# Two-layer trunk with dilated attention, gated linear attention and convolutional feed-forward

A Trainium2 kernel in Tile, and a series of changes to it. Each change is traced through the code, then its result is given.

The kernel keeps the 256-token activation transposed in `x_all` as eight slices of 128 rows and runs an attention layer, a feed-forward block, a gated linear attention layer and a second feed-forward block, with modulated norms before each. Most weights are loaded through four `raw` slots, split into `hi` and `lo` F32R parts in the three-slot tags `whi` and `wlo`, and multiplied by `mm3` as three accumulating matmuls. PSUM is shared by three tags: "p" with two banks, "s" and "t" with three each. The relative-position bias is built once in `rows`, stored to the DRAM tile `rows_d`, and read back by `load_bias` for each head pair with overlapping access patterns. The framework's dependency tracking orders writers, readers and slot releases; the code holds no explicit semaphores.

## The inputs

The reference program's inputs, by name, type and shape:

~~~text
x: float32 [1, 256, 1024]
c: float32 [1, 1024]
w_in_a: float32 [1, 1024, 9216]
w_out_a: float32 [1, 1024, 1024]
rel_bias: float32 [32, 48]
w_in_b: float32 [1, 1024, 3088]
w_gate_b: float32 [1, 16, 512]
b_gate_b: float32 [1, 512]
gnorm_b: float32 [1, 256]
w_out_b: float32 [1, 1024, 1024]
norm_mix: float32 [2, 1024]
norm_ffn: float32 [2, 1024]
w_ada: float32 [2, 1024, 6144]
b_ada: float32 [2, 6144]
w_up: float32 [2, 1024, 5632]
conv_w: float32 [2, 3, 5632]
conv_b: float32 [2, 5632]
w_down: float32 [2, 2816, 1024]
norm_final: float32 [1024]
~~~

## The kernel

This version passes the check below.

~~~python
import math
from contextlib import ExitStack
import numpy as np
import concourse.bass as bass
import concourse.tile as tile
from concourse import mybir
from concourse.masks import make_identity
from concourse._compat import with_exitstack
F32 = mybir.dt.float32
EXP_LN = "natural_log_exp_and_others"
F32R = mybir.dt.float32r
U32 = mybir.dt.uint32
AF = mybir.ActivationFunctionType
ALU = mybir.AluOpType
P = 128
D = 1024
T = 256
KT = D // P
E = 64
NPAIR = 8
NG = 3
FF = 2816
NFF = FF // P
NH_B = 4
CH = 64
EPS = 1e-6
NEG = -1e30
CONFIGS = ((128, 1), (512, 4), (2048, 16))
N_BUCKETS = 32
MAX_DISTANCE = 2048
ROWS = ((0, 512), (2, 256), (1, 256))
NROW = 1024
BCOLS = 2 * P + T + 1
C_BADA = 0
C_NMIX = C_BADA + 96
C_NFFN = C_NMIX + 16
C_NFIN = C_NFFN + 16
C_CW = C_NFIN + 8
C_CB = C_CW + 2 * 3 * 44
C_BG = C_CB + 2 * 44
C_GN = C_BG + 4
C_END = C_GN + 2
ADA_ORDER = [x for kt in range(KT) for x in ((0, kt), (1, kt))]
ADA_ORDER += [(2, kt) for kt in range(KT)]
ADA_ORDER += [x for kt in range(KT) for x in ((3, kt), (4, kt))]
ADA_ORDER += [(5, kt) for kt in range(KT)]
@with_exitstack
def trunk(ctx: ExitStack, tc: tile.TileContext, I, out):
    nc = tc.nc
    PSUM = bass.MemoryType.PSUM
    const = ctx.enter_context(tc.tile_pool(name="const", bufs=1))
    state = ctx.enter_context(tc.tile_pool(name="state", bufs=1))
    wraw = ctx.enter_context(tc.tile_pool(name="wraw", bufs=4))
    wspl = ctx.enter_context(tc.tile_pool(name="wspl", bufs=3))
    tmp = ctx.enter_context(tc.tile_pool(name="tmp", bufs=3))
    psum = ctx.enter_context(tc.tile_pool(name="psum", bufs=2, space=PSUM))
    dram = ctx.enter_context(tc.tile_pool(name="dram", bufs=1, space=bass.MemoryType.DRAM))
    cycle = iter("pstpstst" * 1000)
    def bank(name="ps", tag=None):
        tag = tag or next(cycle)
        return psum.tile([P, 512], F32, tag=tag, name=name, bufs={"p": 2, "s": 3, "t": 3}[tag])
    mm = nc.tensor.matmul
    def exp_ln_after(last):
        with tc.issue_after(last.ins):
            nc.scalar.preload_act_table_set(EXP_LN)
    c_row = wspl.tile([P, 2048], F32, tag="whi", name="c_row")
    nc.sync.dma_start(c_row[:1, :D], I["c"])
    x_all = state.tile([P, KT, T], F32, name="x_all")
    x = [x_all[:, kt, :] for kt in range(KT)]
    for i in range(2):
        nc.sync.dma_start(x_all[:, 4 * i : 4 * i + 4, :], I["xT"][:, 4 * i : 4 * i + 4, :])
    small = const.tile([P, C_END], F32, name="small")
    nc.sync.dma_start(small, I["small"])
    def col(at):
        return small[:, at : at + 1]
    ones_row = const.tile([1, P], F32, name="ones_row")
    nc.vector.memset(ones_row, 1.0)
    ones_d = const.tile([P, P], F32, name="ones_d")
    nc.vector.memset(ones_d, 1.0 / D)
    ones_v = const.tile([P, P], F32, name="ones_v")
    nc.vector.memset(ones_v, 1.0 / 256)
    eps = const.tile([P, 1], F32, name="eps")
    nc.vector.memset(eps, EPS)
    ident = const.tile([P, P], F32, name="ident")
    make_identity(nc, ident)
    c_bc = const.tile([P, D], F32, name="c_bc")
    for n in range(2):
        ps = bank("cb", "t")
        mm(ps, ones_row, c_row[:1, 512 * n : 512 * n + 512], start=True, stop=True)
        silu = nc.scalar.activation(c_bc[:, 512 * n : 512 * n + 512], ps, AF.Silu)
    exp_ln_after(silu)
    mod = {}
    def ada_chunk(l, n, engines="vv"):
        raw = wraw.tile([P, 2048], F32, tag="raw", name="ada_raw")
        nc.sync.dma_start(raw, I["w_ada"][l, n])
        for s in range(2):
            piece, kt = ADA_ORDER[2 * n + s]
            dot = tmp.tile([P, 1], F32, tag="dot", name="dot", bufs=4)
            w = raw[:, D * s : D * s + D]
            if engines[s] == "v":
                nc.vector.tensor_tensor_reduce(
                    w, w, c_bc, op0=ALU.mult, op1=ALU.add, scale=1.0, scalar=0.0, accum_out=dot,
                )
            else:
                nc.gpsimd.tensor_tensor(w, w, c_bc, op=ALU.mult)
                nc.scalar.activation(w, w, AF.Identity, accum_out=dot)
            m = state.tile([P, 1], F32, tag=f"mod{l}{piece}{kt}", name="mod")
            b = col(C_BADA + 48 * l + 8 * piece + kt)
            if piece in (1, 4):
                g = col((C_NMIX if piece == 1 else C_NFFN) + 8 * l + kt)
                sc = tmp.tile([P, 1], F32, tag="sc", name="sc", bufs=4)
                nc.vector.tensor_scalar(sc, dot, b, 1.0, op0=ALU.add, op1=ALU.add)
                nc.vector.tensor_tensor(m, sc, g, op=ALU.mult)
            else:
                nc.vector.tensor_tensor(m, dot, b, op=ALU.add)
            mod[l, piece, kt] = m
    def split(src, n, pool=True):
        raw = wraw.tile([P, 2048], F32, tag="raw", name="raw")
        nc.sync.dma_start(raw[:, :n], src)
        hi = wspl.tile([P, 2048], F32R, tag="whi", name="whi")
        lo = wspl.tile([P, 2048], F32R, tag="wlo", name="wlo")
        for i in range(0, n, n // 2):
            c = slice(i, i + n // 2)
            nc.scalar.copy(hi[:, c], raw[:, c])
        cuts = [0, n // 2, n] if not pool else [0, 3 * n // 8, 3 * n // 4, n]
        for i, (a, b) in enumerate(zip(cuts, cuts[1:])):
            eng = nc.gpsimd if i == 2 else nc.vector
            eng.tensor_tensor(lo[:, a:b], raw[:, a:b], hi[:, a:b].bitcast(F32), op=ALU.subtract)
        return hi, lo
    def mm3(ps, a, b, start, stop):
        mm(ps, a[0], b[0], start=start, stop=False)
        mm(ps, a[0], b[1], start=False, stop=False)
        mm(ps, a[1], b[0], start=False, stop=stop)
    def hpart(name, dt, n=KT):
        return [state.tile([P, T], dt, tag=f"{name}{k}", name=name) for k in range(n)]
    def rstd_of(squares, ones, tag=None):
        ps = bank("ms", tag)
        for i, sq in enumerate(squares):
            mm(ps[:, :T], ones, sq, start=(i == 0), stop=(i == len(squares) - 1))
        ln = tmp.tile([P, T], F32, tag="ln", name="ln", bufs=2)
        nc.scalar.activation(ln, ps[:, :T], AF.Ln, bias=eps[:, 0:1])
        r = tmp.tile([P, T], F32, tag="rstd", name="rstd", bufs=2)
        nc.scalar.activation(r, ln, AF.Exp, scale=-0.5)
        return r
    sums = {}
    def add_square(kt):
        sq = tmp.tile([P, T], F32, tag="sq", name="sq")
        nc.scalar.activation(sq, x[kt], AF.Square)
        if kt in (0, KT - 1):
            sums[kt > 0] = sq
        else:
            acc = tmp.tile([P, T], F32, tag="sqacc", name="sqacc")
            nc.vector.tensor_tensor(acc, sums[0], sq, op=ALU.add)
            sums[0] = acc
    h_hi, h_lo = hpart("hhi", F32R), hpart("hlo", F32R)
    def by_residue(ap):
        return ap.rearrange("p (i r) -> p r i", r=2)
    def in_order(ap):
        return ap.rearrange("p (r i) -> p i r", r=2)
    def grouped(ap):
        return ap.rearrange("p (r i) -> p r i", r=2)
    def normed(l, sub, squares=None):
        r = rstd_of(squares or [sums[0], sums[1]], ones_d)
        for kt in range(KT):
            xr = tmp.tile([P, T], F32, tag="xr", name="xr")
            a, sh = mod[l, 3 * sub + 1, kt], mod[l, 3 * sub, kt]
            nc.vector.scalar_tensor_tensor(xr, x[kt], a[:, 0:1], r, op0=ALU.mult, op1=ALU.mult)
            src, hi, lo = xr[:, :], h_hi[kt][:, :], h_lo[kt][:, :]
            if (l, sub) == (0, 0):
                src, hi, lo = by_residue(src), grouped(hi), grouped(lo)
            nc.scalar.activation(hi, src, AF.Identity, bias=sh[:, 0:1])
            nc.vector.scalar_tensor_tensor(
                lo, src, sh[:, 0:1], hi.bitcast(F32), op0=ALU.add, op1=ALU.subtract
            )
        return [(h_hi[kt], h_lo[kt]) for kt in range(KT)]
    def residual(l, sub, kt, ps):
        g = mod[l, 3 * sub + 2, kt]
        nc.vector.scalar_tensor_tensor(x[kt], ps, g[:, 0:1], x[kt], op0=ALU.mult, op1=ALU.add)
    def parts(w, at, n=P):
        return w[0][:, at : at + n], w[1][:, at : at + n]
    tab = const.tile([33, 48], F32, name="tab")
    nc.sync.dma_start(tab[:32, :], I["rel_bias"])
    nc.vector.memset(tab[32:33, :], 1.0)
    oh = wspl.tile([P, 2048], F32, tag="whi", name="oh")
    nc.sync.dma_start(oh[:33, :NROW], I["onehot"])
    rows = wspl.tile([P, 2048], F32, tag="wlo", name="rows")
    at = 0
    for g, n in ROWS:
        ps = bank("rows", "s")
        c = slice(at, at + n)
        mm(ps[:16, :n], tab[:, 16 * g : 16 * g + 16], oh[:33, c], start=True, stop=True)
        nc.vector.tensor_copy(rows[:16, c], ps[:16, :n])
        at += n
    rows_d = dram.tile([16, NROW], F32, name="rows_d")
    at_pool = tc.tile_pool(name="att", bufs=2)
    att = at_pool.__enter__()
    def load_bias(u):
        b = att.tile([P, 2, BCOLS], F32, tag="bias", name="bias")
        r = rows_d[:, :]
        for hh in range(2):
            at = r.offset + (2 * u + hh) * NROW
            src = bass.AP(r.tensor, at, [[2, P], [1, T + 1]])
            nc.sync.dma_start(b[:, hh, 2 * P :], src)
            src = bass.AP(r.tensor, at + 512, [[1, P], [256, 2], [1, P]])
            nc.sync.dma_start(b[:, hh, 0 : 2 * P].rearrange("p (g x) -> p g x", g=2), src)
        return b
    squares = []
    for kt in range(KT):
        sq = att.tile([P, T], F32, tag=f"ohi{kt}", name="sq", bufs=1)
        nc.vector.tensor_tensor(sq, x[kt], x[kt], op=ALU.mult)
        squares.append(sq)
    w0 = []
    for kt in range(KT):
        ada_chunk(0, kt, "pv" if kt else "vv")
        w0.append(split(I["w0"][kt], 15 * P, pool=False))
        if kt == 2:
            nc.sync.dma_start(rows_d, rows[:16, :NROW])
    h = normed(0, 0, squares=squares)
    o_hi, o_lo = [], []
    rest = [(0, n) for n in range(8, 24)] + [(1, n) for n in range(24)]
    def next_ada():
        if rest:
            ada_chunk(*rest.pop(0))
    def attend(u, q, k, v, bias):
        p_t = []
        for hh in range(2):
            e = slice(E * hh, E * hh + E)
            p = att.tile([P, 2, 512], F32, tag="prob", name="prob")
            m = tmp.tile([P, 8], F32, tag="m", name="m")
            b = bias[:, hh, :]
            for n in range(2):
                s = bank("s", "s")
                mm(s[:, 0:T], q[0][e, P * n : P * n + P], k[0][e, :], start=True, stop=True)
                for g in (1, 2):
                    c = slice(P * n, P * n + P)
                    mm(s[:, P * g + P : P * g + 2 * P], q[g][e, c], k[g][e, c], start=True, stop=True)
                first = BCOLS - 2 + n
                back = bass.AP(b.tensor, b.offset + first, [b.ap[0], [T - 1 - first, 2], [-1, T]])
                nc.vector.tensor_tensor_reduce(
                    p[:, n, :].rearrange("p (a b) -> p a b", a=2), s.rearrange("p (a b) -> p a b", a=2), back,
                    op0=ALU.add, op1=ALU.max, scale=1.0, scalar=-3e38, accum_out=m[:, n : n + 1],
                )
            nc.vector.tensor_scalar(m[:, 2:4], m[:, 0:2], -1.0, None, op0=ALU.mult)
            for n in range(2):
                nc.scalar.activation(p[:, n, :], p[:, n, :], AF.Exp, bias=m[:, 2 + n : 3 + n],
                                     accum_out=m[:, 4 + n : 5 + n])
            nc.vector.reciprocal(m[:, 6:8], m[:, 4:6])
            dg = att.tile([P, 2, P], F32, tag="dg", name="dg")
            for n in range(2):
                nc.vector.tensor_scalar(dg[:, n, :], ident, m[:, 6 + n : 7 + n], None, op0=ALU.mult)
            pt = att.tile([P, 2, 512], F32, tag="pt", name="pt")
            for n in range(2):
                t = bank("t", "t")
                for j in range(2):
                    keys = by_residue(p[:, j, 0:T])[:, n, :]
                    mm(t[:, P * j : P * j + P], keys, dg[:, j, :], start=True, stop=True)
                for g in (1, 2):
                    mm(t[:, P * g + P : P * g + 2 * P], p[:, n, P * g + P : P * g + 2 * P], dg[:, n, :],
                       start=True, stop=True)
                (nc.vector.tensor_copy if n else nc.scalar.copy)(pt[:, n, :], t)
            p_t.append(pt)
        po = bank("po", "t")
        for n in range(2):
            for hh in range(2):
                mm(po[E * hh : E * hh + E, :T], v[n][:, E * hh : E * hh + E], p_t[hh][:, n, 0:T],
                   start=(n == 0), stop=False)
        for n in range(2):
            for g in (1, 2):
                for hh in range(2):
                    mm(po[E * hh : E * hh + E, P * n : P * n + P],
                       v[n][:, P * g + E * hh : P * g + E * hh + E],
                       p_t[hh][:, n, P * g + P : P * g + 2 * P], start=False, stop=(n == 1 and g == 2))
        hi = att.tile([P, T], F32R, tag=f"ohi{u}", name="ohi", bufs=1)
        lo = att.tile([P, T], F32R, tag=f"olo{u}", name="olo", bufs=1)
        src, hv, lv = in_order(po[:, :T]), *(z.rearrange("p (i r) -> p i r", r=2) for z in (hi, lo))
        nc.scalar.copy(hv, src)
        nc.vector.tensor_tensor(lv, src, hv.bitcast(F32), op=ALU.subtract)
        o_hi.append(hi)
        o_lo.append(lo)
    def evacuate(q, k, g, pq, pk):
        nc.scalar.mul(q[g], pq, 0.125)
        if g == 0:
            nc.vector.tensor_copy(k[g].rearrange("p (i r) -> p i r", r=2), in_order(pk))
        else:
            nc.vector.tensor_copy(k[g], pk)
    for u in range(NPAIR):
        bias = load_bias(u)
        q = [att.tile([P, T], F32, tag=f"q{g}", name="q") for g in range(NG)]
        k = [att.tile([P, T], F32, tag=f"k{g}", name="k") for g in range(NG)]
        v = [att.tile([P, NG * P], F32, tag=f"v{t}", name="v") for t in range(2)]
        if u == 0:
            b0 = [bank("pqk", tg) for tg in "ssspp"]
            pqk = [b[:, T * i : T * i + T] for b in b0[:3] for i in range(2)]
            pv = b0[3:]
            b1 = [bank("pqk", "t") for _ in range(3)]
            pqk1 = [b[:, T * i : T * i + T] for b in b1 for i in range(2)]
            for kt in range(KT):
                s, e = kt == 0, kt == KT - 1
                for i in range(2 * NG):
                    mm3(pqk[i][:, :T], parts(w0[kt], P * i), h[kt], s and i % 2 == 0, e and i % 2 == 1)
                wv = parts(w0[kt], 6 * P, NG * P)
                for t in range(2):
                    ht = [y[:, P * t : P * t + P] for y in h[kt]]
                    mm3(pv[t][:, : NG * P], ht, wv, s, e)
                for i in range(2 * NG):
                    mm3(pqk1[i], parts(w0[kt], 9 * P + P * i), h[kt], s and i % 2 == 0, e and i % 2 == 1)
        if u < 2:
            for g in range(NG):
                evacuate(q, k, g, (pqk, pqk1)[u][2 * g], (pqk, pqk1)[u][2 * g + 1])
        else:
            for g in range(NG):
                w = split(I["wqk"][u - 2, g], 2048)
                pqk = bank("pqk", "p")
                pq, pk = pqk[:, :T], pqk[:, T:]
                for kt in range(KT):
                    s, e = kt == 0, kt == KT - 1
                    mm3(pq[:, :T], parts(w, 2 * P * kt), h[kt], s, False)
                    mm3(pk[:, :T], parts(w, 2 * P * kt + P), h[kt], False, e)
                evacuate(q, k, g, pq, pk)
        if u > 0:
            pv = [bank("pv", "p") for _ in range(2)]
            for half in range(2):
                w = split(I["wv"][u - 1, half], 1536)
                for k4 in range(4):
                    kt = 4 * half + k4
                    wv = parts(w, 384 * k4, 384)
                    for t in range(2):
                        ht = [y[:, P * t : P * t + P] for y in h[kt]]
                        mm3(pv[t][:, :384], ht, wv, kt == 0, kt == KT - 1)
        nc.scalar.copy(v[0], pv[0][:, :384])
        nc.vector.tensor_copy(v[1], pv[1][:, :384])
        attend(u, q, k, v, bias)
        if 0 < u < NPAIR - 1:
            for n in range(3):
                next_ada()
    o = list(zip(o_hi, o_lo))
    def project(src, o, l, sub):
        for n in range(4):
            w = split(src[n], 2048)
            ps = bank("py", "ppst"[n])
            order = [(kt, i) for kt in range(KT) for i in range(2)]
            if n == 3:
                order.sort(key=lambda x: x[1])
            for kt, i in order:
                mm3(ps[:, T * i : T * i + T], parts(w, 2 * P * kt + P * i), o[kt],
                    (kt, i) == order[0], (kt, i) == order[-1])
            for i in range(2):
                residual(l, sub, 2 * n + i, ps[:, T * i : T * i + T])
                add_square(2 * n + i)
    project(I["w_out_a"], o, 0, 0)
    at_pool.__exit__(None, None, None)
    def ffn(l):
        h = normed(l, 1)
        with tc.tile_pool(name=f"ffn{l}", bufs=2) as pool:
            g_hi = [pool.tile([P, T], F32R, tag=f"ghi{i}", name="ghi", bufs=1) for i in range(NFF)]
            g_lo = [pool.tile([P, T], F32R, tag=f"glo{i}", name="glo", bufs=1) for i in range(NFF)]
            for i in range(NFF):
                w = split(I["w_up"][l, i], 2048)
                pab = bank("pab")
                pu = [pab[:, :T], pab[:, T:]]
                for kt in range(KT):
                    for s in range(2):
                        mm3(pu[s][:, :T], parts(w, 2 * P * kt + P * s), h[kt], kt == 0 and s == 0, kt == KT - 1 and s == 1)
                ab = []
                for s in range(2):
                    f = i + NFF * s
                    cw = [col(C_CW + 132 * l + 44 * j + f) for j in range(3)]
                    r = pool.tile([P, T], F32, tag=f"r{s}", name="r")
                    u = pu[s]
                    nc.scalar.activation(r, u[:, :T], AF.Identity, scale=cw[2], bias=col(C_CB + 44 * l + f))
                    nc.vector.scalar_tensor_tensor(r[:, 1:T], u[:, 0 : T - 1], cw[1], r[:, 1:T],
                                                   op0=ALU.mult, op1=ALU.add)
                    nc.vector.scalar_tensor_tensor(r[:, 2:T], u[:, 0 : T - 2], cw[0], r[:, 2:T],
                                                   op0=ALU.mult, op1=ALU.add)
                    ab.append(r)
                sa = pool.tile([P, T], F32, tag="sa", name="sa")
                silu = nc.scalar.activation(sa, ab[0], AF.Silu)
                g32 = pool.tile([P, T], F32, tag="g32", name="g32")
                nc.vector.tensor_tensor(g32, sa, ab[1], op=ALU.mult)
                nc.scalar.copy(g_hi[i], g32)
                nc.vector.tensor_tensor(g_lo[i], g32, g_hi[i].bitcast(F32), op=ALU.subtract)
                if i % (3, 5)[l] == 2 and i < 20:
                    next_ada()
            exp_ln_after(silu)
            for f2 in range(0, KT, 2):
                pd = [bank("pd") for _ in range(2)]
                for half, f in ((0, 0), (0, 1), (1, 0), (1, 1)):
                    w = split(I["w_down"][l, f2 + f, half], 11 * P)
                    for j in range(11):
                        i = 11 * half + j
                        mm3(pd[f][:, :T], parts(w, P * j), (g_hi[i], g_lo[i]), i == 0, i == NFF - 1)
                for f in range(2):
                    residual(l, 1, f2 + f, pd[f][:, :T])
                    add_square(f2 + f)
                    if l == 0 and f2 < 6:
                        next_ada()
    ffn(0)
    gl_pool = tc.tile_pool(name="gla", bufs=1)
    gla = gl_pool.__enter__()
    def gt(shape, name, dt=F32, bufs=1, tag=None):
        return gla.tile(shape, dt, tag=tag or name, name=name, bufs=bufs)
    nbg = gt([P, NH_B], "nbg")
    nc.vector.tensor_scalar(nbg, small[:, C_BG : C_BG + 4], -1.0, None, op0=ALU.mult)
    keep = gt([P, NH_B * T], "keep", tag="D")
    nc.gpsimd.memset(keep, 1.0)
    nc.gpsimd.memset(keep.rearrange("p (n c) -> p n c", c=CH)[:, :, 0:1], 0.0)
    h = normed(1, 0)
    causal = gt([P, P], "causal")
    nc.sync.dma_start(causal, I["causal"])
    w_gl = split(I["w_glr"], 7 * 16 + P)
    w_g = gt([16, 512], "w_g")
    nc.sync.dma_start(w_g, I["w_gate"])
    ps = bank("glr")
    for kt in range(KT):
        mm3(ps[:, :T], parts(w_gl, 16 * kt), h[kt], kt == 0, kt == KT - 1)
    glr = gt([16, T], "glr")
    nc.vector.tensor_copy(glr, ps[:16, :T])
    nz = gt([P, NH_B * T], "nz", tag="A")
    for hd in range(NH_B):
        ps = bank("z")
        mm(ps[:, :T], w_g[:, P * hd : P * hd + P], glr, start=True, stop=True)
        nc.scalar.activation(nz[:, T * hd : T * hd + T], ps[:, :T], AF.Identity,
                             scale=-1.0, bias=nbg[:, hd : hd + 1])
    ea = gt([P, NH_B * T], "ea", tag="B")
    nc.scalar.activation(ea, nz, AF.Abs)
    nc.scalar.activation(ea, ea, AF.Exp, scale=-1.0)
    nc.scalar.activation(ea, ea, AF.Ln, bias=1.0)
    sp = gt([P, NH_B * T], "sp", tag="C")
    nc.vector.scalar_tensor_tensor(sp, nz, 0.0, ea, op0=ALU.max, op1=ALU.add)
    cs = gt([P, NH_B * T], "cs")
    nc.vector.tensor_tensor_scan(cs, keep, sp, 0.0, op0=ALU.mult, op1=ALU.add)
    cs3 = cs.rearrange("p (n c) -> p n c", c=CH)
    last = cs3[:, :, CH - 1 : CH]
    e_q, e_k, e_d = (gt([P, NH_B * T], n, tag=t) for n, t in (("e_q", "A"), ("e_k", "B"), ("e_d", "D")))
    nc.scalar.activation(e_q, cs, AF.Exp, scale=-1.0 / 16)
    nc.scalar.activation(e_k, cs, AF.Exp, scale=1.0 / 16)
    dl = gt([P, NH_B * T], "dl", tag="C")
    nc.vector.tensor_tensor(dl.rearrange("p (n c) -> p n c", c=CH), cs3,
                            last.to_broadcast([P, NH_B * 4, CH]), op=ALU.subtract)
    nc.scalar.activation(e_d, dl, AF.Exp, scale=1.0 / 16)
    dec = gt([P, NH_B * 4], "dec")
    nc.scalar.activation(dec, last.rearrange("p n c -> p (n c)"), AF.Exp, scale=-1.0 / 16)
    pv = [[bank("pv", tg) for _ in range(2)] for tg in "ps"]
    for n in range(4):
        w = split(I["w_v_b"][n], 2048)
        if n:
            next_ada()
        for i in range(2):
            kt = 2 * n + i
            for t in range(2):
                ht = [y[:, P * t : P * t + P] for y in h[kt]]
                for s in range(2):
                    mm3(pv[t][s], ht, parts(w, D * i + 512 * s, 512), kt == 0, kt == KT - 1)
    v = [gt([P, D], f"v{t}") for t in range(2)]
    for t in range(2):
        nc.scalar.copy(v[t][:, 0:512], pv[t][0])
        nc.vector.tensor_copy(v[t][:, 512:D], pv[t][1])
    s_r = []
    for n in range(4):
        w = split(I["w_r_b"][n], 2048)
        pr = bank("pr")
        for kt in range(KT):
            for s in range(2):
                mm3(pr[:, T * s : T * s + T], parts(w, 2 * P * kt + P * s), h[kt],
                    kt == 0 and s == 0, kt == KT - 1 and s == 1)
        r = gt([P, 2, T], f"sr{n}")
        next_ada()
        silu = nc.scalar.activation(r, pr.rearrange("p (a b) -> p a b", a=2), AF.Silu)
        s_r.append(r)
    exp_ln_after(silu)
    o = []
    for hd in range(NH_B):
        w = split(I["w_qk_b"][hd], 2048)
        pqk = bank("pqk", "p")
        pq, pk = pqk[:, :T], pqk[:, T:]
        for kt in range(KT):
            mm3(pq, parts(w, 2 * P * kt), h[kt], kt == 0, False)
            mm3(pk, parts(w, 2 * P * kt + P), h[kt], False, kt == KT - 1)
        c = slice(T * hd, T * hd + T)
        q_t, k_t, k_d = (gt([P, T], nm, bufs=2) for nm in ("q_t", "k_t", "k_d"))
        nc.vector.scalar_tensor_tensor(q_t, pq, P ** -0.5, e_q[:, c], op0=ALU.mult, op1=ALU.mult)
        nc.vector.tensor_tensor(k_t, pk, e_k[:, c], op=ALU.mult)
        nc.vector.tensor_tensor(k_d, pk, e_d[:, c], op=ALU.mult)
        a_t = []
        ps = bank("a", "s")
        for t in range(2):
            c = slice(P * t, P * t + P)
            mm(ps[:, c], k_t[:, c], q_t[:, c], start=True, stop=True)
            a = gt([P, P], f"a{t}", bufs=2)
            nc.gpsimd.memset(a, 0.0)
            nc.vector.copy_predicated(a, causal.bitcast(U32), ps[:, c])
            a_t.append(a)
        ps = bank("kdt", "t")
        kd = gt([P, T], "kdT", bufs=2)
        for t in range(2):
            c = slice(P * t, P * t + P)
            nc.tensor.transpose(ps[:, c], k_d[:, c], ident)
        nc.vector.tensor_copy(kd, ps[:, :T])
        vh = slice(T * hd, T * hd + T)
        st = []
        for n in range(3):
            t, r = n // 2, slice(CH * (n % 2), CH * (n % 2) + CH)
            ps = bank("kv", "stt"[n])
            mm(ps[:, :T], kd[r, P * t : P * t + P], v[t][r, vh], start=True, stop=True)
            s = gt([P, T], f"st{n}")
            if n == 0:
                nc.vector.tensor_copy(s, ps[:, :T])
            else:
                nc.vector.scalar_tensor_tensor(s, st[-1], dec[:, 4 * hd + n : 4 * hd + n + 1], ps[:, :T],
                                               op0=ALU.mult, op1=ALU.add)
            st.append(s)
        po = bank("o", "s")
        for et in range(2):
            ev = slice(T * hd + P * et, T * hd + P * et + P)
            for t in range(2):
                d = po[:, T * et + P * t : T * et + P * t + P]
                mm(d, v[t][:, ev], a_t[t], start=True, stop=False)
                for n in range(2 * t, 2 * t + 2):
                    if n:
                        mm(po[:, T * et + CH * n : T * et + CH * n + CH],
                           st[n - 1][:, P * et : P * et + P], q_t[:, CH * n : CH * n + CH],
                           start=False, stop=(n % 2 == 1))
        sq = gt([P, 2 * T], "osq", bufs=2)
        nc.scalar.activation(sq, po, AF.Square)
        acc = gt([P, T], "oacc", bufs=2)
        nc.vector.tensor_tensor(acc, sq[:, 0:T], sq[:, T : 2 * T], op=ALU.add)
        rr = rstd_of([acc], ones_v, "t")
        for et in range(2):
            i = 2 * hd + et
            on = gt([P, T], "on", bufs=2)
            nc.vector.scalar_tensor_tensor(on, po[:, T * et : T * et + T], col(C_GN + et), rr,
                                           op0=ALU.mult, op1=ALU.mult)
            nc.vector.tensor_tensor(on, on, s_r[hd][:, et, :], op=ALU.mult)
            hi, lo = gt([P, T], f"ohi{i}", F32R), gt([P, T], f"olo{i}", F32R)
            nc.scalar.copy(hi, on)
            nc.vector.tensor_tensor(lo, on, hi.bitcast(F32), op=ALU.subtract)
            o.append((hi, lo))
    project(I["w_out_b"], o, 1, 0)
    gl_pool.__exit__(None, None, None)
    ffn(1)
    with tc.tile_pool(name="fin", bufs=1) as pool:
        y = pool.tile([P, KT, T], F32, name="y")
        xg = pool.tile([P, 2, T], F32, name="xg")
        for kt in range(2):
            nc.gpsimd.tensor_scalar(xg[:, kt, :], x[kt], col(C_NFIN + kt), None, op0=ALU.mult)
        r = rstd_of([sums[0], sums[1]], ones_d)
        for kt in range(2):
            nc.gpsimd.tensor_tensor(y[:, kt, :], xg[:, kt, :], r, op=ALU.mult)
        for kt in range(2, KT):
            nc.vector.scalar_tensor_tensor(y[:, kt, :], x[kt], col(C_NFIN + kt), r, op0=ALU.mult, op1=ALU.mult)
        for eng, a, b in ((nc.sync, 2, 5), (nc.scalar, 0, 2), (nc.sync, 5, 8)):
            eng.dma_start(out[a:b].rearrange("k p t -> p k t"), y[:, a:b, :])
def _bias_onehot():
    oh = np.zeros((33, NROW), np.float32)
    exact = N_BUCKETS // 2
    at = 0
    for g, size in ROWS:
        window, dilation = CONFIGS[g]
        dist = np.arange(512) - 255 if g == 0 else 2 * (np.arange(256) - 127)
        n = np.maximum(dist, exact).astype(np.float32)
        large = exact + (
            np.log(n / np.float32(exact)) / np.float32(math.log(MAX_DISTANCE / exact)) * np.float32(N_BUCKETS - exact)
        ).astype(np.int32)
        bucket = np.where(dist < exact, dist, np.minimum(large, N_BUCKETS - 1))
        ok = (dist >= 0) & (dist <= window) & (dist % dilation == 0) & (dist < T)
        for j in range(size):
            oh[bucket[j] if ok[j] else 32, at + j] = 1.0 if ok[j] else NEG
        at += size
    return oh
def _laid_out(a):
    A = {}
    def vec(v):
        return v.reshape(-1, P).T
    A["c"] = a["c"]
    A["small"] = np.concatenate(
        [vec(a[n]) for n in ("b_ada", "norm_mix", "norm_ffn", "norm_final", "conv_w", "conv_b", "b_gate_b", "gnorm_b")],
        axis=1,
    )
    A["xT"] = a["x"][0].T.reshape(KT, P, T).transpose(1, 0, 2)
    wa = a["w_ada"].reshape(2, D, 6, KT, P)
    wa = np.stack([wa[:, :, p, k, :] for p, k in ADA_ORDER], axis=1)
    A["w_ada"] = wa.reshape(2, 24, 2, D, P).transpose(0, 1, 4, 2, 3).reshape(2, 24, P, 2 * D)
    A["rel_bias"] = a["rel_bias"]
    A["onehot"] = _bias_onehot()
    w = a["w_in_a"][0].reshape(KT, P, NG, 3, NPAIR, P)
    qk = w[:, :, :, 0:2]
    A["w0"] = np.concatenate(
        [
            qk[:, :, :, :, 0].reshape(KT, P, 6 * P),
            w[:, :, :, 2, 0].reshape(KT, P, 3 * P),
            qk[:, :, :, :, 1].reshape(KT, P, 6 * P),
        ],
        axis=2,
    )
    A["wqk"] = qk[:, :, :, :, 2:].transpose(4, 2, 1, 0, 3, 5).reshape(6, NG, P, 2048)
    A["wv"] = w[:, :, :, 2, 1:].reshape(2, 4, P, NG, 7, P).transpose(4, 0, 2, 1, 3, 5).reshape(7, 2, P, 1536)
    def pairs(w):
        n = w.shape[1] // 256
        return w.reshape(KT, P, n, 256).transpose(2, 1, 0, 3).reshape(n, P, 2048)
    A["w_out_a"] = pairs(a["w_out_a"][0])
    A["w_out_b"] = pairs(a["w_out_b"][0])
    wu = a["w_up"].reshape(2, KT, P, 2, NFF, P)
    A["w_up"] = wu.transpose(0, 4, 2, 1, 3, 5).reshape(2, NFF, P, 2048)
    wd = a["w_down"].reshape(2, 2, 11, P, KT, P)
    A["w_down"] = wd.transpose(0, 4, 1, 3, 2, 5).reshape(2, KT, 2, P, 11 * P)
    wb = a["w_in_b"][0]
    A["w_qk_b"] = wb[:, 0:1024].reshape(KT, P, 2, NH_B, P).transpose(3, 1, 0, 2, 4).reshape(NH_B, P, 2048)
    A["w_v_b"] = wb[:, 1024:2048].reshape(4, 2, P, D).transpose(0, 2, 1, 3).reshape(4, P, 2 * D)
    A["w_glr"] = wb[:, 2048:2064].reshape(KT, P, 16).transpose(1, 0, 2).reshape(P, KT * 16)
    A["w_glr"] = np.pad(A["w_glr"], ((0, 0), (0, P - 16)))
    A["w_r_b"] = pairs(wb[:, 2064:])
    A["w_gate"] = a["w_gate_b"][0]
    s, t = np.arange(P)[:, None], np.arange(P)[None, :]
    A["causal"] = ((s // CH == t // CH) & (s <= t)).astype(np.float32)
    return {k: np.ascontiguousarray(v) for k, v in A.items()}
def build(arrays):
    import concourse.bacc as bacc
    nc = bacc.Bacc("TRN2", target_bir_lowering=False, num_devices=1)
    I = {
        k: nc.dram_tensor(f"in_{k}", v.shape, mybir.dt.from_np(v.dtype), kind="ExternalInput").ap()
        for k, v in arrays.items()
    }
    out = nc.dram_tensor("out_y", (KT, P, T), F32, kind="ExternalOutput").ap()
    with tile.TileContext(nc) as tc:
        trunk(tc, I, out)
    return nc
def kernel(**inputs):
    from concourse.bass_utils import run_bass_kernel_spmd
    arrays = _laid_out({k: np.asarray(v) for k, v in inputs.items()})
    nc = build(arrays)
    r = run_bass_kernel_spmd(nc, [{f"in_{k}": v for k, v in arrays.items()}], core_ids=[0])
    y = r.results[0]["out_y"]
    return np.ascontiguousarray(y.reshape(D, T).T.reshape(1, T, D))
~~~

## The check

Each version is built for the chip and then run in the instruction-level simulator with its race detector on. The run must end, and the outputs must be finite and agree with the reference within bounds. A version can fail by a data race (a PSUM bank conflict among them), a semaphore race, a deadlock, NaN or inf, wrong values, a read of memory that it has not written, or a refusal by the build. The simulator fills memory that was never written with NaN and refuses most reads of bytes that still belong to an earlier tile. Tile gives a tile its slot at its first write; tiles of one tag take their slots in the order in which the code first writes them, while other ready work may be reordered; a deadlock over slots is found when the kernel is built.

## Change 1, to the kernel above

~~~diff
--- before.py
+++ after.py
@@ -192,6 +192,7 @@
         nc.vector.tensor_copy(rows[:16, c], ps[:16, :n])
         at += n
     rows_d = dram.tile([16, NROW], F32, name="rows_d")
+    nc.sync.dma_start(rows_d, rows[:16, :NROW])
     at_pool = tc.tile_pool(name="att", bufs=2)
     att = at_pool.__enter__()
     def load_bias(u):
@@ -211,10 +212,8 @@
         squares.append(sq)
     w0 = []
     for kt in range(KT):
-        ada_chunk(0, kt, "pv" if kt else "vv")
+        ada_chunk(0, kt, "pv")
         w0.append(split(I["w0"][kt], 15 * P, pool=False))
-        if kt == 2:
-            nc.sync.dma_start(rows_d, rows[:16, :NROW])
     h = normed(0, 0, squares=squares)
     o_hi, o_lo = [], []
     rest = [(0, n) for n in range(8, 24)] + [(1, n) for n in range(24)]
~~~

The store of `rows` into `rows_d` moves from the third pass of the `w0` loop to just after the tile is declared, and the first `ada_chunk` call takes "pv" like the others. Two things are to be checked: whether `rows_d` receives all three column ranges of `rows` before `load_bias` reads it, and whether the GpSimd and ScalarE path gives `dot` the full sum for chunk 0.

`ROWS` gives widths 512, 256 and 256, so the three copies `nc.vector.tensor_copy(rows[:16, c], ps[:16, :n])` fill columns 0:512, 512:768 and 768:1024, and `NROW` is 1024. The store follows that loop in the code and reads `rows[:16, :NROW]`, so it depends on all three copies. `load_bias` is first called in the `NPAIR` loop and depends on the store through `rows_d`. Its patterns reach column 2·127 + 256 = 510 and column 512 + 127 + 256 + 127 = 1022, in rows 0 to 15, all of them stored.

In chunk 0, `ADA_ORDER[0]` is `(0, 0)`, and "p" sends `raw[:, 0:1024]` to GpSimd, which multiplies it in place by `c_bc`; both lie in SBUF. ScalarE then reads all 1024 products with `AF.Identity` and `accum_out=dot`. The Trainium skill's "ScalarE activation tables" page says this output adds the results along the free dimension, so `dot` is the full sum over `D`. The VectorE half uses columns 1024:2048, and the add into `m` waits for `dot`.

Verdict: it passes the check.

Result: the version passed the check.

## Change 2, to the kernel above

~~~diff
--- before.py
+++ after.py
@@ -178,22 +178,25 @@
         nc.vector.scalar_tensor_tensor(x[kt], ps, g[:, 0:1], x[kt], op0=ALU.mult, op1=ALU.add)
     def parts(w, at, n=P):
         return w[0][:, at : at + n], w[1][:, at : at + n]
-    tab = const.tile([33, 48], F32, name="tab")
-    nc.sync.dma_start(tab[:32, :], I["rel_bias"])
-    nc.vector.memset(tab[32:33, :], 1.0)
-    oh = wspl.tile([P, 2048], F32, tag="whi", name="oh")
-    nc.sync.dma_start(oh[:33, :NROW], I["onehot"])
-    rows = wspl.tile([P, 2048], F32, tag="wlo", name="rows")
-    at = 0
-    for g, n in ROWS:
-        ps = bank("rows", "s")
-        c = slice(at, at + n)
-        mm(ps[:16, :n], tab[:, 16 * g : 16 * g + 16], oh[:33, c], start=True, stop=True)
-        nc.vector.tensor_copy(rows[:16, c], ps[:16, :n])
-        at += n
-    rows_d = dram.tile([16, NROW], F32, name="rows_d")
     at_pool = tc.tile_pool(name="att", bufs=2)
     att = at_pool.__enter__()
+    def bias_rows():
+        tab = const.tile([33, 48], F32, name="tab")
+        nc.sync.dma_start(tab[:32, :], I["rel_bias"])
+        nc.vector.memset(tab[32:33, :], 1.0)
+        oh = wspl.tile([P, 2048], F32, tag="whi", name="oh")
+        nc.sync.dma_start(oh[:33, :NROW], I["onehot"])
+        rows = wspl.tile([P, 2048], F32, tag="wlo", name="rows")
+        at = 0
+        for g, n in ROWS:
+            ps = bank("rows", "s")
+            c = slice(at, at + n)
+            mm(ps[:16, :n], tab[:, 16 * g : 16 * g + 16], oh[:33, c], start=True, stop=True)
+            nc.vector.tensor_copy(rows[:16, c], ps[:16, :n])
+            at += n
+        rows_d = dram.tile([16, NROW], F32, name="rows_d")
+        nc.sync.dma_start(rows_d, rows[:16, :NROW])
+        return rows_d
     def load_bias(u):
         b = att.tile([P, 2, BCOLS], F32, tag="bias", name="bias")
         r = rows_d[:, :]
@@ -214,7 +217,7 @@
         ada_chunk(0, kt, "pv" if kt else "vv")
         w0.append(split(I["w0"][kt], 15 * P, pool=False))
         if kt == 2:
-            nc.sync.dma_start(rows_d, rows[:16, :NROW])
+            rows_d = bias_rows()
     h = normed(0, 0, squares=squares)
     o_hi, o_lo = [], []
     rest = [(0, n) for n in range(8, 24)] + [(1, n) for n in range(24)]
~~~

The code that builds `tab`, `oh`, `rows` and `rows_d` moves into a function `bias_rows`, called in the `w0` loop after the third split, with the store at its end. Two things are to be checked: whether `load_bias` reads the `rows_d` that `bias_rows` returns, and whether `oh` and `rows` get their `whi` and `wlo` slots without waiting on work that itself waits for the "s" banks of `rows`.

`load_bias` takes `rows_d` from `trunk`, where `rows_d = bias_rows()` assigns it at `kt == 2`, before `load_bias(0)` is called. The first place holds.

Tag `whi` has three slots. Its first writes now come in the order `c_row`, the `hi` tiles of splits 0, 1 and 2, then `oh`. `c_row` goes free after the two matmuls that read it, so the three `hi` tiles fill the tag and `oh` needs one of them released, at the earliest the `hi` of split 0. That tile is read by the `kt == 0` matmuls at `u == 0`, among them those into `pqk`, whose three banks carry tag "s".

Tag "s" has three banks, and the three `rows` banks precede `pqk` in code order. Each is first written by a matmul that reads `oh[:33, c]`. So `oh` waits for `hi`, `hi` for the `pqk` matmuls, these for the `rows` banks, and those for `oh`. Behind `oh`, splits 3 to 6 cannot write `hi`; their tiles keep all four `raw` slots, and `ada_chunk(0, 7)` cannot load. The kernel deadlocks.

Verdict: it deadlocks.

Result: the version deadlocked.

~~~text
DeadlockException: Deadlock detected!
Tile oh_203 (needed by I-204, InstDMACopy from kernel.py::188) is waiting for a slot of tag 'whi' of pool 'wspl' (bufs=3); all of that tag's slots are held by whi_152, whi_173, whi_194.
Tile ada_raw_301 (needed by I-302, InstDMACopy from kernel.py::95) is waiting for a slot of tag 'raw' of pool 'wraw' (bufs=4); all of that tag's slots are held by raw_230, raw_251, raw_272, raw_293.
If the tiles on a line above must be live at the same time, raise bufs= for their tag or give some of them another tag.
  line 633, in kernel: nc = build(arrays)
  line 627, in build: with tile.TileContext(nc) as tc:
~~~

## Change 3, on top of change 1

~~~diff
--- before.py
+++ after.py
@@ -208,7 +208,10 @@
     squares = []
     for kt in range(KT):
         sq = att.tile([P, T], F32, tag=f"ohi{kt}", name="sq", bufs=1)
-        nc.vector.tensor_tensor(sq, x[kt], x[kt], op=ALU.mult)
+        if kt % 2:
+            nc.vector.tensor_tensor(sq, x[kt], x[kt], op=ALU.mult)
+        else:
+            nc.scalar.activation(sq, x[kt], AF.Square)
         squares.append(sq)
     w0 = []
     for kt in range(KT):
@@ -465,6 +468,8 @@
         r = gt([P, 2, T], f"sr{n}")
         next_ada()
         silu = nc.scalar.activation(r, pr.rearrange("p (a b) -> p a b", a=2), AF.Silu)
+        for et in range(2):
+            nc.gpsimd.tensor_scalar(r[:, et, :], r[:, et, :], col(C_GN + et), None, op0=ALU.mult)
         s_r.append(r)
     exp_ln_after(silu)
     o = []
@@ -523,6 +528,8 @@
         nc.scalar.activation(sq, po, AF.Square)
         acc = gt([P, T], "oacc", bufs=2)
         nc.vector.tensor_tensor(acc, sq[:, 0:T], sq[:, T : 2 * T], op=ALU.add)
+        og = gt([P, 2, T], "og", bufs=2)
+        nc.vector.tensor_tensor(og, po.rearrange("p (a b) -> p a b", a=2), s_r[hd], op=ALU.mult)
         rr = rstd_of([acc], ones_v, "t")
         for et in range(2):
             i = 2 * hd + et
~~~

Even-numbered `squares` move to ScalarE, `s_r` is scaled in place on GpSimd by the `C_GN` columns, and a tile `og` receives the product of `po` and `s_r`. Two things are to be checked: whether each even `sq` holds the square of `x[kt]` when `rstd_of` reads it, and whether the `C_GN` weight enters each `on` exactly once.

For `kt` 0, 2, 4 and 6, ScalarE writes `sq` from `x[kt]` with `AF.Square`. The matmul in `rstd_of` reads that tile and waits for its writer, and `x[kt]` is first changed by `residual` in `project`. The first place holds.

`on` is still `po` times `col(C_GN + et)` times `rr`, then times `s_r[hd]`, which GpSimd has already scaled by the same column. The weight enters twice, and `og` is never read. That is a fault of values, met only if the kernel is built.

Per partition, rounded to 32 bytes, `gla` held 20,480 bytes for `A` to `D` and `cs`; 32,768 for `v`, `sr`, `ohi`, `olo`; 6,144 for `q_t`, `k_t`, `k_d`; 3,072 for `st`; 4,096 for `osq`; 8,192 for `a`, `kdT`, `oacc`, `on`; 3,680 for the rest: 78,432. `og` adds 2 · 2,048, making 82,528. The open pools `const`, `state`, `wraw`, `wspl` and `tmp` hold 131,584. The Trainium skill's "SBUF" page gives about 208 KiB usable, leaving about 81,408, so `gla` does not fit.

Verdict: the build refuses it.

Result: the version was refused by the build.

~~~text
ValueError: Not enough space for pool "gla" with 80.59375 kb per partition, max_allocated=0 in MemoryType.SB. There was 79.34375 kb per partition left
  Pool allocated at kernel.py:401
  line 636, in kernel: nc = build(arrays)
  line 631, in build: trunk(tc, I, out)
~~~

## Change 4, to the kernel above

~~~diff
--- before.py
+++ after.py
@@ -192,6 +192,7 @@
         nc.vector.tensor_copy(rows[:16, c], ps[:16, :n])
         at += n
     rows_d = dram.tile([16, NROW], F32, name="rows_d")
+    nc.sync.dma_start(rows_d, rows[:16, :NROW])
     at_pool = tc.tile_pool(name="att", bufs=2)
     att = at_pool.__enter__()
     def load_bias(u):
@@ -207,7 +208,10 @@
     squares = []
     for kt in range(KT):
         sq = att.tile([P, T], F32, tag=f"ohi{kt}", name="sq", bufs=1)
-        nc.vector.tensor_tensor(sq, x[kt], x[kt], op=ALU.mult)
+        if kt % 2:
+            nc.vector.tensor_tensor(sq, x[kt], x[kt], op=ALU.mult)
+        else:
+            nc.scalar.activation(sq, x[kt], AF.Square)
         squares.append(sq)
     w0 = []
     for kt in range(KT):
~~~

The store of `rows` into `rows_d` is also issued right after the tile is declared, with the store at `kt == 2` kept, and even-numbered `squares` are computed by ScalarE. Two things are to be checked: whether `rows` keeps its `wlo` slot and contents until both stores have read it, without blocking the `w0` splits, and whether every `sq` is complete when `normed` uses `squares`.

In tag `wlo`, `rows` and the `lo` tiles of splits 0 and 1 fill three slots, so the `lo` of split 2 needs one of them released. The slot of `rows` is released after the three copies and both stores. The store at `kt == 2` stands after split 2 in the code but takes nothing from it; it needs only the copies and the earlier store, since both write `rows_d`. Loads ahead of it are six `raw` tiles in four slots; the last two can reuse the slots of chunk 0 and split 0, which wait for no later `lo`. In `whi`, splits 1 and 2 take the slots of `c_row` and `oh`. No circle forms, and both stores write the same 16 × 1024 values before `load_bias` reads.

The eight `sq` tiles have eight tags `ohi0` to `ohi7`, four written by ScalarE and four by VectorE. `rstd_of` issues one accumulating matmul per tile, `start` at `i == 0` and `stop` at 7, and each waits for its own writer. The `hi` of `attend`, in the same tag, waits for that matmul.

Verdict: it passes the check.

Result: the version passed the check.
